# A change to a kernel

A Trainium2 kernel in raw Bass. Each change is traced through the code before it is run; then its result is given, and at the end why.

## The inputs

From the reference program:

~~~python
D_MODEL = 1024
BATCH = 1
SEQ = 256
DEPTH = 2
N_MIXERS = 2
N_HEADS = 16
HEAD_DIM = D_MODEL // N_HEADS
BLOCK_Q = 128
POOL_WINDOWS = (2, 4, 8, 16)
N_POOL_GROUPS = len(POOL_WINDOWS)
POOL_GROUP = D_MODEL // N_POOL_GROUPS
D_FF = 2816
PLE_DIM = 256
EPS = 1e-6
CHUNK = 64
Q_BLOCK = 128
ROPE_THETA = 10000.0
LN_EPS = 1e-5
RMS_EPS = 1e-6
DN_ALPHA = (2 * DEPTH) ** 0.25
DN_BETA = (8 * DEPTH) ** -0.25
N_MLA = (DEPTH + 1) // 2
N_DSA = DEPTH // 2
MLA_HEADS = 8
MLA_NOPE = 128
MLA_ROPE = 64
MLA_V = 128
MLA_Q_RANK = 384
MLA_KV_RANK = 256
MLA_IN = MLA_Q_RANK + MLA_KV_RANK + MLA_ROPE
DSA_HEADS = 8
DSA_HEAD_DIM = D_MODEL // DSA_HEADS
IDX_HEADS = 8
IDX_DIM = 64
DSA_TOPK_MAX = 256
DSA_HD = DSA_HEADS * DSA_HEAD_DIM
DSA_IN = 3 * DSA_HD + IDX_HEADS * IDX_DIM + IDX_DIM + IDX_HEADS
PEER_HEADS = 8
PEER_NKEYS = 128
PEER_EXPERTS = PEER_NKEYS * PEER_NKEYS
PEER_QDIM = 256
PEER_TOPK = 16
PEER_TOK_BLOCK = 128
_drawn_inputs = setup_inputs
def setup_inputs(seed=0):
    out = dict(first_inputs(seed))
    for name, value in second_inputs(seed + 1).items():
        if name != "x":
            out[name + "_2"] = value
    return out
def setup_inputs(seed=0):
    import zlib
    import numpy as np
    out = dict(_drawn_inputs(seed))
    spreads = {}
    factors = {'q_norm': 3.008,
     'k_norm': 3.19,
     'norm_ple': 3.528,
     'mla_q_norm_2': 8.0,
     'mla_kv_norm_2': 8.0}
    for name, (base, spread) in spreads.items():
        noise = np.random.default_rng([zlib.crc32(name.encode()), seed]).standard_normal(out[name].shape)
        drawn = base * np.exp(spread * noise) if base else spread * noise
        out[name] = __import__('jax').numpy.asarray(drawn.astype(out[name].dtype))
    for name, factor in factors.items():
        out[name] = (out[name] * factor).astype(out[name].dtype)
    return out
~~~

## The kernel

This version passes the check below. Parts that the changes do not touch are left out, as marked.

~~~python
import numpy as np
from contextlib import ExitStack, contextmanager
import concourse.bass as bass
from concourse import mybir
F32 = mybir.dt.float32
F32R = mybir.dt.float32r
U32 = mybir.dt.uint32
ALU = mybir.AluOpType
ACT = mybir.ActivationFunctionType
AX_X = mybir.AxisListType.X
P = 128
D = 1024
T = 256
TB = T // P
HALVES = 2
PARTS = TB * HALVES
KD = D // P
DEPTH = 2
# ... lines 19 to 22 left out
EPS, LN_EPS = 1e-6, 1e-5
# ... lines 24 to 28 left out
NK = 128
K16 = 16
UNIT = 1024
RAW, SPLIT = 6, 4
# ... lines 33 to 35 left out
TURN = 12
RING = 6
HOT = 4
QUERY_TURN, KEY_TURN = 1, 6
IDENT, IOTA, HALF, ONE, QG, KG, G_MLA = 0, 128, 256, 257, 258, 259, 260
G_NORM = 265
G_LN = G_NORM + 8 * KD
N_CONST = G_LN + 2 * DEPTH * 2 * KD
# ... lines 44 to 49 left out
A_XN, A_SQ = 28672, 30720
# ... lines 51 to 79 left out
    at = 0
# ... lines 81 to 92 left out
    for at in FFN_AT:
# ... lines 94 to 102 left out
ROW_RING, DIAG_RING, GROUP = 9, 8, 2
# ... lines 104 to 114 left out
    at = 0
# ... lines 116 to 122 left out
BEST_AT = [next(u for u in range(len(TOPK)) if (5, n) in TOPK[u]) for n in range(ITEMS)]
EXP_AT = {BEST_AT[n] + (1 if n else 2): n for n in range(ITEMS)}
# ... lines 125 to 130 stand in the diff
PAIRED_GROUPS = (PICKS - SINGLES) // GROUP
E_INDEX, E_DIAG, E_ROWS, E_XP = 6144, 6400, 7424, 25856
Q_EARLY = 5
FIRST_CHAIN = {5: (0, 1), 6: (2, 3), 7: (4, 5), 8: (6,)}
class Tally:
    def __init__(self, eng, start=()):
        self.eng, self.at, self.step, self.i = eng, dict(start), {}, None
    def value(self, sem):
        v = self.at.get(sem.name, 0)
        return v if self.i is None else v + self.step.get(sem.name, 0) * self.i
    def after(self, sem, n=1):
        self.at[sem.name] = self.at.get(sem.name, 0) + n
        return self.value(sem)
    skip = after
# ... lines 145 to 147 left out
        self.step = {s.name: n for s, n in steps}
# ... lines 149 to 155 left out
        self.i, self.step = None, {}
def program(nc, stream, x_in_dram, consts, stickc, poolc, scalec, ropec, lnc, subkeys, out):
    with ExitStack() as ctx:
# ... lines 159 to 169 left out
        act_hi, act_lo = act_both[:, 0], act_both[:, 1]
# ... lines 171 to 176 left out
        def sem(name):
            return ctx.enter_context(nc.semaphore(name))
        x = sb("x", [P, TB, D])
        cst = sb("cst", [P, N_CONST])
        zero = sb("zero", [1, P], F32R)
        small = sb("small", [P, 96])
# ... lines 183 to 187 left out
        ps = ctx.enter_context(nc.psum_tensor("ps", [P, 8, 512], F32))
# ... lines 189 to 191 left out
        unit_used = sem("unit_used")
        x_in = [sem(f"x_in{b}") for b in range(TB)]
        consts_in, stick_in, pool_in, rope_in, ln_in, subkeys_in = (
# ... lines 195 to 206 left out
        dve_step = sem("dve_step")
        x_ready = sem("x_ready")
# ... lines 209 to 214 stand in the diff
        rstd_ready = sem("rstd_ready")
        scale_ready = sem("scale_ready")
        rows_ready = sem("rows_ready")
        turned = sem("turned")
        turned_hi = sem("turned_hi")
        act_ready = sem("act_ready")
# ... lines 221 to 259 left out
        eh_ready = sem("eh_ready")
# ... lines 261 to 276 left out
        ident = cst[:, IDENT:IDENT + P]
# ... lines 278 to 282 left out
        def blk(at, n, w=T):
# ... lines 284 to 287 left out
        xT = blk(A_XN, KD)
# ... lines 289 to 323 left out
        gate_cells = nc.dram_tensor("gate_cells", [NK * NK * T, 1], F32)
        token = sb("token", [P, TB])
        cell, experts = hot[:, 0, :].bitcast(U32), hot[:, 1, :]
        both_rows = nc.dram_tensor("both_rows", [NK * NK, 2 * D], F32)
# ... lines 328 to 377 left out
        def _(pool):
# ... lines 379 to 384 left out
            def norm(ready=rstd_ready):
                for b in range(TB):
                    power(b, 16 + b, 1, ready)
            def x_changed(n=PARTS):
                pool.wait_ge(x_ready, t.after(x_ready, n))
# ... lines 390 to 427 left out
            def load_gates(copies):
                rows = gate_cells.rearrange("(c i t) o -> c i (t o)", c=NK, i=NK)
# ... lines 430 to 462 left out
            for i in range(DEPTH):
# ... lines 464 to 470 left out
                else:
                    pool.dma_start(area(A_POOLC, 2048), poolc).then_inc(pool_in, 16)
                    pool.dma_start(area(A_SCALE, D), scalec).then_inc(pool_in, 16)
# ... lines 474 to 480 left out
                x_changed()
                norm(scale_ready)
                relayed(2 * i + 1)
                x_changed()
            for i in range(DEPTH):
# ... lines 486 to 491 stand in the diff
                    power(0, 16, 2)
# ... lines 493 to 495 left out
                if i == 1:
                    pool.wait_ge(o_done, N_PAIRS + DEPTH * H2)
# ... lines 498 to 501 left out
                if i == 1:
                    t.skip(x_ready, TB)
                if i == 1:
                    gather()
                    norm()
                    continue
# ... lines 508 to 514 stand in the diff
            units = [0]
            def step(ins):
                ins.then_inc(act_step, 1)
                act.wait_ge(act_step, t.after(act_step))
            def split(n=1):
                for _ in range(n):
                    u = units[0]
                    units[0] += 1
                    act.wait_ge(landed[u % RAW], t.after(landed[u % RAW], 16))
                    free = t.after(unit_used)
                    if u >= SPLIT:
                        act.wait_ge(unit_used, free)
                    act.activation(w_hi[:, u % SPLIT, :], raw[:, u % RAW, :], ACT.Copy).then_inc(hi_done, 1)
            def unit_steps(n):
                return [(landed[s], 16 * n // RAW) for s in range(RAW)] + [(unit_used, n)]
            def square(b, h, first=False):
# ... lines 531 to 535 left out
                act.activation(sq[:, b, half(h)], x[:, b, half(h)], ACT.Square,
                               accum_out=small[:, n:n + 1]).then_inc(stat_ready, 1)
# ... lines 538 to 541 left out
            def turned_high(gain=None, banks=range(4), at=4):
                for b in banks:
                    act.wait_ge(turned, t.after(turned))
                    if gain is None:
                        ins = act.activation(act_hi[:, 2 * b:2 * b + 2, :], ps[:, at + b, :], ACT.Copy)
                    else:
                        for k in (2 * b, 2 * b + 1):
# ... lines 549 to 564 stand in the diff
                    for k in (2 * bank, 2 * bank + 1):
                        g = G_LN + 2 * KD * n + k
                        at = T * (k % 2) + P * b
                        ins = act.activation(query_x[:, k, P * b:P * b + P], ps[:, bank, at:at + P], ACT.Identity,
                                             scale=cst[:, g:g + 1], bias=cst[:, g + KD:g + KD + 1])
                    ins.then_inc(x_turned, 1)
            def keep_turned(dst, banks, gain=1.0):
                for n, b in enumerate(banks):
                    act.wait_ge(turned, t.after(turned))
                    act.activation(dst[:, 512 * n:512 * n + 512], ps[:, b, :], ACT.Copy,
                                   scale=gain).then_inc(turned_kept, 1)
            def product_done(pending=0):
                act.wait_ge(unit_used, t.value(unit_used) + pending)
            def keep_acc(dst, s, n=D, func=ACT.Copy, roots=0, pending=0):
# ... lines 579 to 581 left out
                for b in range(TB):
                    scale = small[:, 16 + b:17 + b] if roots else 1.0
# ... lines 584 to 669 left out
            def layer_norm(blocks=range(TB)):
                for b in blocks:
                    act.wait_ge(mean_ready, t.after(mean_ready))
                    act.activation(sq[:, b, :], x[:, b, :], ACT.Square,
                                   bias=small[:, 12 + b:13 + b],
                                   accum_out=small[:, 4 + b:5 + b]).then_inc(stat_ready, 1)
# ... lines 676 to 694 left out
            def gathered():
# ... lines 696 to 713 left out
                for n in range(ITEMS):
                    units = item_units(n)
                    for g in range(K16 // GROUP):
                        pair = K16 // GROUP * n + g
# ... lines 718 to 735 left out
            for i in range(DEPTH):
# ... lines 737 to 753 left out
                else:
# ... lines 755 to 757 left out
                    for n in range(PARTS):
# ... lines 759 to 763 left out
                        act.activation(q_tok[:, b, half(h)], acc(0)[:, b, half(h)], ACT.Copy,
                                       scale=small[:, 16 + b:17 + b]).then_inc(acc_kept, 1)
# ... lines 766 to 775 left out
                for b in range(TB):
                    act.activation(sigma[:, b, :], acc(0)[:, b, :], ACT.Sigmoid,
                                   scale=small[:, 16 + b:17 + b]).then_inc(sigma_ready, 1)
            t.skip(x_ready, PARTS)
            for i in range(DEPTH):
                if i == 0:
# ... lines 782 to 788 stand in the diff
                    for b in range(TB):
                        for n, (lo, hi) in enumerate(((0, Q_RANK), (Q_RANK, 704))):
                            if (b, n) == (TB - 1, 1):
                                product_done(1)
                            else:
                                act.wait_ge(latent_part, HALVES * b + n + 1)
# ... lines 795 to 799 left out
                    act.wait_ge(turned, t.after(turned))
# ... lines 801 to 835 left out
                else:
                    relu = blk(S_RELU, 2, PAIR)
                    def relus(heads):
                        for h in heads:
                            act.wait_ge(i_done, t.after(i_done))
                            if h >= 2:
# ... lines 842 to 848 stand in the diff
                    act.wait_ge(turned, t.after(turned))
                    act.activation(area(S_KIT, T), ps[:, 2, 0:T], ACT.Copy).then_inc(turned_kept, 1)
# ... lines 851 to 861 left out
                    keep_turned(area(A_QT, 2048), range(4))
                    keep_turned(area(A_KT, 2048), range(4, 8))
# ... lines 864 to 880 stand in the diff
                        keep_scores(0)
                    keep_query(u, used)
# ... lines 883 to 888 left out
                for c in range(NK):
                    if c >= NK - ITEMS:
                        act.wait_ge(scores_taken, c - (NK - ITEMS) + 1)
                    act.wait_ge(unit_used, t.value(unit_used) + 1)
# ... lines 893 to 900 left out
                def chunk_high(c):
                    act.wait_ge(weighted, c + 1)
                    act.activation(act_hi[:, c % RING, :], keep[:, c, :], ACT.Copy).then_inc(eh_hi, 1)
                for c in range(RING):
                    chunk_high(c)
# ... lines 906 to 914 stand in the diff
            units = [0]
            relayed = [0]
            def step(ins):
                ins.then_inc(dve_step, 1)
                dve.wait_ge(dve_step, t.after(dve_step))
            def split(n=1):
                for _ in range(n):
                    u = units[0]
                    units[0] += 1
                    dve.wait_ge(hi_done, t.after(hi_done))
                    dve.tensor_tensor(w_lo[:, u % RAW, :], raw[:, u % RAW, :],
                                      w_hi[:, u % SPLIT, :].bitcast(F32), ALU.subtract).then_inc(lo_done, 1)
            def product_done(pending=0):
                dve.wait_ge(unit_used, t.at[hi_done.name] + pending - SPLIT)
            def inverse_root(b, squares, eps):
                dve.tensor_scalar(small[:, b:b + 1], squares, 1.0 / D, eps, ALU.mult,
                                  ALU.add).then_inc(var_ready, 1)
                dve.wait_ge(rstd_ready, t.after(rstd_ready))
            def turned_low(gain=None, at=4):
                for b in range(4):
                    dve.wait_ge(turned_hi, t.after(turned_hi))
                    if gain is None:
                        ins = dve.tensor_tensor(act_lo[:, 2 * b:2 * b + 2, :].rearrange("p k t -> p (k t)"),
                                                ps[:, at + b, :],
                                                act_hi[:, 2 * b:2 * b + 2, :].rearrange("p k t -> p (k t)").bitcast(F32),
                                                ALU.subtract)
# ... lines 941 to 943 left out
                    ins.then_inc(act_ready, 1)
# ... lines 945 to 955 stand in the diff
                step(dve.tensor_tensor(small[:, at:at + 1], small[:, at:at + 1], small[:, at + 1:at + 2], ALU.add))
                dve.tensor_scalar(small[:, b:b + 1], small[:, at:at + 1], 1.0 / D, EPS, ALU.mult,
                                  ALU.add).then_inc(var_ready, 1)
            def early_norm(g, pending, first=False, at=4):
# ... lines 960 to 1130 left out
            def residual(b, h, c):
                step(dve.scalar_tensor_tensor(x[:, b, c], x[:, b, c], ALPHA, acc(0)[:, b, c], ALU.mult, ALU.add,
                                              accum_out=small[:, 8 + HALVES * b + h:9 + HALVES * b + h]))
            def mean(b):
                at = 8 + HALVES * b
# ... lines 1136 to 1163 stand in the diff
                early_norm(4 * i, SPLIT if i == 0 else 3, i == 0, 0 if i else 4)
                ffn()
# ... lines 1166 to 1190 left out
                for n in range(PARTS):
# ... lines 1192 to 1195 left out
                    dve.tensor_tensor(x[:, b, c], sq[:, b, c], x[:, b, c], ALU.add).then_inc(x_ready, 1)
            for i in range(DEPTH):
                if i == 0:
# ... lines 1199 to 1207 stand in the diff
                    dve.wait_ge(turned_hi, t.after(turned_hi))
                    low_with_gain(0, ps[:, 2, 0:T], G_MLA)
                    low_with_gain(1, ps[:, 2, T:2 * T], G_MLA).then_inc(act_ready, 1)
                    dve.wait_ge(turned_hi, t.after(turned_hi))
                    low_with_gain(2, ps[:, 3, 0:T], G_MLA).then_inc(act_ready, 1)
# ... lines 1213 to 1232 left out
                    dve.wait_ge(rstd_ready, t.after(rstd_ready))
# ... lines 1234 to 1236 left out
                    rope(heads_of(M_ROT, H2, ROPE), heads_of(M_QR, H2, ROPE), heads_of(M_RA, H2, ROPE),
                         heads_of(M_RB, H2, ROPE), tables, 32).then_inc(rows_ready, 1)
                    dve.wait_ge(turned_hi, t.after(turned_hi))
                    low_with_gain(3, ps[:, 2, 0:T], G_MLA)
                    low_with_gain(4, ps[:, 2, T:2 * T], G_MLA).then_inc(act_ready, 1)
                    split(3)
                    split(2)
                    split(2)
# ... lines 1245 to 1251 stand in the diff
                    wide = (S_ROPE + 512, S_ROPE + 640)
                    i_tok = tok(S_I, 584)
                    kid = tok(S_KID, P)
                    rope(heads_of(S_IROT, H2, IDX), heads_of(S_I, H2, IDX, 584), heads_of(S_RA, H2, IDX),
                         heads_of(S_RB, H2, IDX), tables, 32)
                    step(rope(kid[:, :, 0:IDX].unsqueeze(2), heads_of(S_I, 1, IDX, 584, 512),
# ... lines 1258 to 1264 stand in the diff
                    relu, score = blk(S_RELU, 2, PAIR), area(S_IDX, PAIR)
                    def index_score(heads):
                        for h in heads:
                            dve.wait_ge(relu_done, t.after(relu_done))
                            for b, (lo, hi) in enumerate(((0, P), (P, PAIR))):
# ... lines 1270 to 1286 left out
                    rope(heads_of(S_KROT, H2, P), heads_of(A_K, H2, P), heads_of(S_RA, H2, P),
                         heads_of(S_RB, H2, P), wide, 64).then_inc(rows_ready, 1)
# ... lines 1289 to 1296 left out
                    t.skip(acc_kept)
                    step(dve.tensor_scalar(sel, work, TAKEN / 2, NEG, ALU.is_gt, ALU.mult))
# ... lines 1299 to 1310 stand in the diff
                            room[:, X_P0:X_P0 + 2 * T].rearrange("p (k a) -> p k a", a=K16),
                            room[:, X_I1:X_I1 + 2 * K16])
# ... lines 1313 to 1331 left out
                def first8_at(n):
                    p1, _, _, _, _ = scratch(n)
# ... lines 1334 to 1342 left out
                def second8(n):
                    p1, _, _, _, _ = scratch(n)
# ... lines 1345 to 1347 left out
                def second8_at(n):
                    p1, ca, _, _, _ = scratch(n)
# ... lines 1350 to 1354 left out
                def best8(n):
                    _, ca, cb, _, _ = scratch(n)
# ... lines 1357 to 1360 left out
                def best16(n):
                    _, _, cb, _, _ = scratch(n)
# ... lines 1363 to 1369 left out
                def decode(n):
                    _, _, _, eq, key = scratch(n)
# ... lines 1372 to 1552 left out
                def chunk_low(c):
                    dve.wait_ge(eh_hi, c + 1)
                    dve.tensor_tensor(act_lo[:, c % RING, :], keep[:, c, :], act_hi[:, c % RING, :].bitcast(F32),
                                      ALU.subtract).then_inc(eh_ready, 1)
# ... lines 1557 to 1560 left out
                weigh_chunk(RING + 1)
                for c in range(NK - RING):
                    split()
# ... lines 1564 to 1571 stand in the diff
            units = [0]
            def unit():
                pe.wait_ge(lo_done, t.after(lo_done))
                units[0] += 1
                return units[0] - 1
            def mm3(dst, lhs, rhs, first, last, **kw):
                pe.matmul(dst, lhs[0], rhs[0], start=first, stop=False, **kw)
                pe.matmul(dst, lhs[0], rhs[1], start=False, stop=False, **kw)
                return pe.matmul(dst, lhs[1], rhs[0], start=False, stop=last, **kw)
            def w(s, lo, n):
# ... lines 1582 to 1589 stand in the diff
                    for b in range(TB):
                        lhs = a(at + k, P * b, P)
                        for lo in range(0, n, 512):
                            m = min(512, n - lo)
                            ins = mm3(ps[:, 4 * set_ + 2 * b + lo // 512, 0:m], lhs, w(s, lo, m), k == 0,
                                      k == n_units - 1)
                            if by_part is not None and k == n_units - 1 and (b, lo) != (TB - 1, 512):
                                ins.then_inc(by_part, 1)
# ... lines 1598 to 1603 stand in the diff
                        ins = pe.transpose(ps[:, bank, T * n + P * b:T * n + P * b + P], src[:, b, :], ident)
                ins.then_inc(turned, 1)
            def turn_rows(src, banks):
                for n, bank in enumerate(banks):
# ... lines 1608 to 1613 stand in the diff
                                       x[:, b, P * k:P * k + P], ident)
                    if k % 2:
                        ins.then_inc(turned, 1)
            def turn_by_halves(src, ready=None, before=0, loaded=None, at=4):
                for b in range(TB):
                    if loaded is not None:
                        pe.wait_ge(loaded[b], 16)
                    for k in range(KD):
                        if ready is not None and k % (KD // HALVES) == 0:
                            pe.wait_ge(ready, before + HALVES * b + k // (KD // HALVES) + 1)
                        ins = pe.transpose(ps[:, at + k // 2, T * (k % 2) + P * b:T * (k % 2) + P * b + P],
                                           src[:, b, P * k:P * k + P], ident)
                        if b == TB - 1 and k % 2:
                            ins.then_inc(turned, 1)
            def norm(src=sq):
                turn_by_halves(src, rows_ready, t.value(rows_ready))
# ... lines 1630 to 1635 stand in the diff
                              start=True, stop=False, skip_group_check=True)
            def ffn():
                def features(bank, fresh=False):
                    s = unit()
                    for k in range(KD):
                        if fresh and k % 2 == 0:
                            pe.wait_ge(act_ready, t.after(act_ready))
                        high, low = w(s, P * k, P)
                        pe.matmul(ps[:, bank, :], high, act_both[:, :, k, :], start=k == 0, stop=k == KD - 1,
                                  skip_group_check=True)
                        ins = pe.matmul(ps[:, bank, T:2 * T], low, act_hi[:, k, :], start=False, stop=k == KD - 1,
                                        skip_group_check=True)
# ... lines 1648 to 1651 left out
                def down(s, last=False):
                    pe.wait_ge(h_lo_ready, t.after(h_lo_ready))
                    slot = unit()
                    for b in range(TB):
                        lhs = h_hi[:, s, P * b:P * b + P], h_lo[:, s, P * b:P * b + P]
                        for h in range(HALVES):
                            ins = mm3(ps[:, 2 * b + h, :], lhs, w(slot, 512 * h, 512), False, last,
                                      skip_group_check=True)
# ... lines 1660 to 1679 left out
            def stick_breaking():
                pe.wait_ge(turned_kept, t.after(turned_kept, 4))
                pe.wait_ge(terms_ready, 1)
                def logits(p):
                    if p >= 4:
                        pe.wait_ge(act_ready, t.after(act_ready))
                    for h in range(2):
                        z, r = logit(p)[:, h, :], slice(64 * h, 64 * h + 64)
                        pe.matmul(z[:, 0:T], kT[r, p, 0:P], qT[r, p, 0:T], start=True, stop=False, skip_group_check=True)
                        ins = pe.matmul(z[:, T:PAIR], kT[r, p, P:T], qT[r, p, P:T], start=False, stop=False,
                                        skip_group_check=True)
# ... lines 1691 to 1698 left out
                def mix(p):
                    pe.wait_ge(w_exp, p + 1)
                    for h in range(2):
# ... lines 1702 to 1705 left out
                        ins = pe.matmul(o[:, 1, :], v_tok[:, 1, v], e[:, T:PAIR], start=False, stop=True,
                                        skip_group_check=True)
# ... lines 1708 to 1763 left out
            for i in range(DEPTH):
# ... lines 1765 to 1785 left out
                else:
# ... lines 1787 to 1789 left out
                    for bank in range(4):
                        if bank % 2 == 0:
                            pe.wait_ge(acc_kept, t.after(acc_kept, 3 if bank == 0 else 1))
                        for n in range(2):
                            c = slice(P * (2 * bank + n), P * (2 * bank + n) + P)
                            dst = ps[:, 4 + bank, T * n:T * n + T]
# ... lines 1796 to 1800 left out
                    for b in range(TB):
                        for g in range(4):
                            if b == 0:
                                pe.wait_ge(act_ready, t.after(act_ready))
                            dst = ps[:, 2 * b + g // 2, T * (g % 2):T * (g % 2) + T]
# ... lines 1806 to 1817 left out
                for b in range(TB):
                    for h in range(HALVES):
# ... lines 1820 to 1822 left out
                        if (b, h) != (TB - 1, HALVES - 1):
                            ins.then_inc(part_done, 1)
                ins.then_inc(unit_used, 3)
                pe.wait_ge(sigma_ready, t.after(sigma_ready, TB))
            t.skip(x_ready, PARTS * (4 * DEPTH - 1))
            for i in range(DEPTH):
                if i == 0:
# ... lines 1830 to 1836 stand in the diff
                    c = [c_tok[:, :, P * k:P * k + P] for k in range(5)]
                    pe.wait_ge(acc_kept, t.after(acc_kept))
# ... lines 1839 to 1841 left out
                    pe.wait_ge(act_ready, t.after(act_ready))
# ... lines 1843 to 1846 left out
                    ins.then_inc(unit_used, 1)
                    pe.wait_ge(act_ready, t.after(act_ready))
# ... lines 1849 to 1882 left out
                else:
                    qiT, kiT = blk(S_IT, 4), area(S_KIT, T)
                    def turn_indexer():
                        pe.wait_ge(acc_kept, t.after(acc_kept))
                        pe.wait_ge(rows_ready, t.after(rows_ready))
# ... lines 1888 to 1896 left out
                                                kiT[r, 0:keys], start=True, stop=True)
                            ins.then_inc(i_done, 1)
# ... lines 1899 to 1905 stand in the diff
                    pe.wait_ge(relu_done, t.after(relu_done, 4))
                    rows(1, KD, fresh=False)
                    pe.wait_ge(acc_kept, t.after(acc_kept))
                    pe.wait_ge(rows_ready, t.after(rows_ready))
                    turn_rows(tok(S_QROT, D), range(4))
                    pe.wait_ge(acc_kept, t.after(acc_kept))
                    pe.wait_ge(rows_ready, t.after(rows_ready))
# ... lines 1913 to 1919 stand in the diff
                    s = unit()
                    for k in range(KD):
                        if k in then:
                            then[k]()
                        if fresh and k % 2 == 0:
                            pe.wait_ge(act_ready, t.after(act_ready))
                        ins = mm3(ps[:, 4 + bank, 0:T], w(s, P * k, P), a(k), k == 0, k == KD - 1)
                    ins.then_inc(unit_used, 1)
# ... lines 1928 to 1963 left out
                def rows_gathered():
# ... lines 1965 to 1993 left out
                    for n in range(ITEMS):
                        units = item_units(n)
                        for g in range(K16 // GROUP):
                            pair = K16 // GROUP * n + g - 1
# ... lines 1998 to 2019 left out
                with t.loop(NK // TURN - 1, [(lo_done, TURN), (work_kept, TURN)]):
                    for j in range(TURN):
                        pe.wait_ge(work_kept, t.after(work_kept))
                        expert_features(j % 4)
                for j in range(NK % TURN):
# ... lines 2025 to 2045 stand in the diff
def _blocks(w):
    return w.reshape(-1, P, w.shape[1])
# ... lines 2048 to 2136 left out
    for at, dim in ((0, ROPE), (512, P)):
# ... lines 2138 to 2173 left out
~~~

## The check

Each version is built for the chip and then run in the instruction-level simulator with its race detector on. The run must end, and the outputs must be finite and agree with the reference within bounds. A version can fail by a data race, a semaphore race, a deadlock, NaN or inf, wrong values, a read of memory that it has not written, or a refusal by the build. The simulator fills memory that was never written with NaN and refuses most reads of bytes that still belong to an earlier tile.

## Change 1, to the kernel above

~~~diff
--- before.py
+++ after.py
@@ -125,6 +125,7 @@
 SEARCHED = max(u for u in range(len(TOPK)) if TOPK[u])
 GAINS_AT, FINISH_AT = SEARCHED + 1, SEARCHED + 5
 GATE_RING = 4
+TAIL, DSA_TAIL = 2, 3
 SINGLES = 8
 GROUPS = [range(p, p + GROUP) for p in range(0, PICKS - SINGLES, GROUP)] + [range(p, p + 1)
                                                                               for p in range(PICKS - SINGLES, PICKS)]
@@ -209,6 +210,7 @@
         stat_ready = sem("stat_ready")
         mean_ready = sem("mean_ready")
         part_done = sem("part_done")
+        first_pair_read = sem("first_pair_read")
         pool_part = sem("pool_part")
         latent_part = sem("latent_part")
         var_ready = sem("var_ready")
@@ -486,6 +488,7 @@
                 at = M_ROPE if i == 0 else S_ROPE
                 pool.dma_start(area(at, ROPE_COLS), ropec).then_inc(rope_in, 16)
                 if i == 1:
+                    x_changed(TB)
                     pool.dma_start(pad[:, :], lnc[2 * i]).then_inc(ln_in, 16)
                 if i == 0:
                     power(2, 18, 2)
@@ -508,7 +511,6 @@
                 scatter_gates()
                 load_gates(range(COPIES_MLA, COPIES_MLA + COPIES_UP))
                 norm()
-                x_changed(TB)
         @block.scalar
         def _(act):
             t = Tally(act, {unit_used.name: -SPLIT})
@@ -549,16 +551,30 @@
                             ins = act.activation(act_hi[:, k, :], ps[:, at + b, (k % 2) * T:(k % 2) * T + T],
                                                  ACT.Copy, scale=cst[:, gain + k:gain + k + 1])
                     ins.then_inc(turned_hi, 1)
+            def scaled_pair(dst, n, pair, lo, hi):
+                act.wait_ge(turned, t.after(turned))
+                for k in (2 * pair, 2 * pair + 1):
+                    g = G_LN + 2 * KD * n + k
+                    ins = act.activation(dst[:, k, lo:hi], ps[:, 4 + pair, (k % 2) * T + lo:(k % 2) * T + hi],
+                                         ACT.Identity, scale=cst[:, g:g + 1], bias=cst[:, g + KD:g + KD + 1])
+                return ins
             def turned_ln(n):
-                for b in range(4):
-                    act.wait_ge(turned, t.after(turned))
-                    for k in (2 * b, 2 * b + 1):
-                        g = G_LN + 2 * KD * n + k
-                        ins = act.activation(xT[:, k, :], ps[:, 4 + b, (k % 2) * T:(k % 2) * T + T], ACT.Identity,
-                                             scale=cst[:, g:g + 1], bias=cst[:, g + KD:g + KD + 1])
-                    step(ins)
-                    act.activation(act_hi[:, 2 * b:2 * b + 2, :], xT[:, 2 * b:2 * b + 2, :],
-                                   ACT.Copy).then_inc(turned_hi, 1)
+                for pair in range(4):
+                    scaled_pair(act_hi, n, pair, 0, T).then_inc(turned_hi, 1)
+            def pair_high(pair, lo=0, hi=T):
+                both = slice(2 * pair, 2 * pair + 2)
+                act.activation(act_hi[:, both, lo:hi], xT[:, both, lo:hi], ACT.Copy).then_inc(turned_hi, 1)
+            def turned_ln_apart(n):
+                scaled_pair(xT, n, 0, 0, P).then_inc(first_pair_read, 1)
+                act.wait_ge(first_pair_read, 1)
+                pair_high(0, 0, P)
+                split()
+                step(scaled_pair(xT, n, 0, P, T))
+                pair_high(0, P, T)
+                for pair in range(1, 4):
+                    step(scaled_pair(xT, n, pair, 0, T))
+                    pair_high(pair)
+                    split(2 if pair == 2 else 1)
             def turned_whole(n, b):
                 for bank in range(4):
                     act.wait_ge(turned, t.after(turned))
@@ -782,7 +798,7 @@
                     turned_high(at=0)
                     split(3)
                 else:
-                    turned_ln(1)
+                    turned_ln_apart(1)
                 if i == 0:
                     c_tok = tok(M_C, 704)
                     split(KD - 1)
@@ -842,7 +858,7 @@
                                 act.wait_ge(relu_used, t.after(relu_used))
                             act.activation(relu[:, h % 2, :], ps[:, 4 + h % 4, 0:PAIR],
                                            ACT.Relu).then_inc(relu_done, 1)
-                    split(KD)
+                    split(KD - 3)
                     keep_acc(tok(S_I, 584), 0, 584)
                     split(4)
                     keep_turned(area(S_IT, 1024), range(2))
@@ -864,17 +880,18 @@
                     attention(S_SM, S_PT)
                 if i == 1:
                     split(KD - SPLIT)
-                    layer_norm()
+                    layer_norm([0])
                     turned_whole(2 * i, 0)
+                    layer_norm([1])
                     first_block()
                     turned_whole(2 * i, 1)
                     gathered()
                     layer_norm([1])
                     continue
-                split(KD - 1)
+                split(KD - TAIL)
                 layer_norm()
-                split()
                 turned_ln(2 * i)
+                split(TAIL)
                 used = t.value(unit_used)
                 for u in range(2 * H2):
                     if u == 2:
@@ -906,9 +923,8 @@
                 for c in range(NK - RING):
                     split()
                     chunk_high(c + RING)
-                split(RING - 1)
+                split(RING - TAIL)
                 layer_norm()
-                split()
         @block.vector
         def _(dve):
             t = Tally(dve)
@@ -945,11 +961,30 @@
             def low_with_gain(k, src, gain):
                 return dve.scalar_tensor_tensor(act_lo[:, k, :], src, cst[:, gain + k:gain + k + 1],
                                                 act_hi[:, k, :].bitcast(F32), ALU.mult, ALU.subtract)
-            def turned_ln():
-                for b in range(4):
+            def pair_low(pair, lo=0, hi=T):
+                both = slice(2 * pair, 2 * pair + 2)
+                dve.tensor_tensor(act_lo[:, both, lo:hi], xT[:, both, lo:hi], act_hi[:, both, lo:hi].bitcast(F32),
+                                  ALU.subtract).then_inc(act_ready, 1)
+            def turned_ln(n):
+                for pair in range(4):
                     dve.wait_ge(turned_hi, t.after(turned_hi))
-                    dve.tensor_tensor(act_lo[:, 2 * b:2 * b + 2, :], xT[:, 2 * b:2 * b + 2, :],
-                                      act_hi[:, 2 * b:2 * b + 2, :].bitcast(F32), ALU.subtract).then_inc(act_ready, 1)
+                    for k in (2 * pair, 2 * pair + 1):
+                        g = G_LN + 2 * KD * n + k
+                        ins = dve.tensor_scalar(xT[:, k, :], ps[:, 4 + pair, (k % 2) * T:(k % 2) * T + T],
+                                                cst[:, g:g + 1], cst[:, g + KD:g + KD + 1], ALU.mult, ALU.add)
+                    step(ins)
+                    pair_low(pair)
+            def first_low():
+                dve.wait_ge(turned_hi, t.after(turned_hi))
+                pair_low(0, 0, P)
+            def turned_ln_apart():
+                split()
+                dve.wait_ge(turned_hi, t.after(turned_hi))
+                pair_low(0, P, T)
+                for pair in range(1, 4):
+                    dve.wait_ge(turned_hi, t.after(turned_hi))
+                    pair_low(pair)
+                    split(2 if pair == 2 else 1)
             def variance(b):
                 dve.wait_ge(stat_ready, t.after(stat_ready, HALVES))
                 at = 8 + HALVES * b
@@ -1136,28 +1171,40 @@
                 step(dve.tensor_tensor(small[:, at:at + 1], small[:, at:at + 1], small[:, at + 1:at + 2], ALU.add))
                 dve.tensor_scalar(small[:, 12 + b:13 + b], small[:, at:at + 1], -1.0 / D, None,
                                   ALU.mult).then_inc(mean_ready, 1)
-            def layer_norm(pending=1):
-                for n in range(PARTS):
+            def layer_norm(pending=1, first_at_once=False, between=None):
+                def summed(n):
                     b, c = part(n, pending)
                     residual(b, n % HALVES, c)
-                    if n % HALVES == HALVES - 1:
-                        mean(b)
-                dve.wait_ge(mean_ready, t.after(mean_ready, TB))
-                for b in range(TB):
+                def variance_of(b):
                     dve.wait_ge(stat_ready, t.after(stat_ready))
-                    inverse_root(b, small[:, 4 + b:5 + b], LN_EPS)
+                    dve.tensor_scalar(small[:, b:b + 1], small[:, 4 + b:5 + b], 1.0 / D, LN_EPS, ALU.mult,
+                                      ALU.add).then_inc(var_ready, 1)
+                def scale(b, between=None):
+                    dve.wait_ge(mean_ready, t.after(mean_ready))
+                    dve.wait_ge(rstd_ready, t.after(rstd_ready))
                     for h in range(HALVES):
                         dve.tensor_scalar(x[:, b, half(h)], x[:, b, half(h)], small[:, 12 + b:13 + b],
                                           small[:, 16 + b:17 + b], ALU.add, ALU.mult).then_inc(rows_ready, 1)
+                        if h == 0 and between is not None:
+                            between()
+                summed(0)
+                summed(1)
+                mean(0)
+                summed(2)
+                variance_of(0)
+                if first_at_once:
+                    scale(0)
+                summed(3)
+                mean(1)
+                if not first_at_once:
+                    scale(0)
+                variance_of(1)
+                scale(1, between)
             def finish_block(b, loaded, value):
                 dve.wait_ge(loaded, value)
                 xb = x[:, b, :]
                 step(dve.tensor_tensor(xb, xb, ln_g, ALU.mult))
                 dve.tensor_tensor(xb, xb, ln_b, ALU.add).then_inc(x_ready, 1)
-            def finish_x():
-                t.after(ln_in, 16)
-                for b in range(TB):
-                    finish_block(b, ln_in, t.value(ln_in))
             step(dve.memset(zero[:, :].bitcast(F32), 0.0))
             dve.memset(hot[:, :, :], 0.0).then_inc(blank_ready, 1)
             for i in range(DEPTH):
@@ -1199,9 +1246,7 @@
                     turned_low(at=0)
                     split(3)
                 else:
-                    turned_ln()
-                    split()
-                    finish_x()
+                    turned_ln_apart()
                 if i == 0:
                     c_tok = tok(M_C, 704)
                     split(KD - 1)
@@ -1245,7 +1290,9 @@
                     t.skip(acc_kept, 3)
                     attention(M_SM, area(M_ROPE + 128, PAIR), [small[:, 22 + b:23 + b] for b in range(TB)])
                 else:
-                    split(KD)
+                    split(KD - 3)
+                    t.after(ln_in, 16)
+                    finish_block(0, ln_in, t.value(ln_in))
                     dve.wait_ge(acc_kept, t.after(acc_kept))
                     dve.wait_ge(rope_in, t.after(rope_in, 16))
                     tables = (S_ROPE, S_ROPE + 64)
@@ -1258,7 +1305,9 @@
                               heads_of(S_RA + 1024, 1, IDX), heads_of(S_RB + 1024, 1, IDX), tables, 32))
                     dve.tensor_scalar(i_tok[:, :, 576:584], i_tok[:, :, 576:584], (H2 * IDX) ** -0.5, None, ALU.mult)
                     dve.tensor_copy(kid[:, :, IDX:P], kid[:, :, 0:IDX]).then_inc(rows_ready, 1)
-                    split(KD)
+                    split(2)
+                    finish_block(1, ln_in, t.value(ln_in))
+                    split(KD - 2)
                     dve.wait_ge(acc_kept, t.after(acc_kept))
                     rope(heads_of(S_QROT, H2, P), heads_of(A_Q, H2, P), heads_of(S_RA, H2, P),
                          heads_of(S_RB, H2, P), wide, 64).then_inc(rows_ready, 1)
@@ -1299,12 +1348,12 @@
                     attention(S_SM, sel, P ** -0.5)
                 if i == 1:
                     split(KD - SPLIT)
-                    layer_norm(pending=SPLIT)
+                    layer_norm(pending=SPLIT, first_at_once=True)
                 else:
-                    split(KD - 1)
-                    layer_norm()
-                    turned_ln()
-                    split()
+                    split(KD - TAIL)
+                    layer_norm(pending=TAIL)
+                    turned_ln(2 * i)
+                    split(TAIL)
                 def scratch(n):
                     room = area(E_ROWS + 2 * D * (ROW_RING - 1), 2 * D) if (i, n) == (1, 0) else pad
                     return (room[:, X_P1:X_P1 + T], room[:, X_CA:X_CA + T], room[:, X_CB:X_CB + T],
@@ -1564,8 +1613,8 @@
                     if c + RING + 2 < NK:
                         weigh_chunk(c + RING + 2)
                     chunk_low(c + RING)
-                split(RING - 1)
-                layer_norm()
+                split(RING - TAIL)
+                layer_norm(TAIL, between=first_low)
         @block.tensor
         def _(pe):
             t = Tally(pe)
@@ -1582,8 +1631,8 @@
                 return w_hi[:, s % SPLIT, lo:lo + n], w_lo[:, s % RAW, lo:lo + n]
             def a(k, lo=0, n=T):
                 return act_hi[:, k, lo:lo + n], act_lo[:, k, lo:lo + n]
-            def rows(set_, n_units, n=D, fresh=True, at=0, then={}, by_part=None, late=()):
-                for k in range(n_units):
+            def rows(set_, n_units, n=D, fresh=True, at=0, then={}, by_part=None, late=(), tail=0, skip=0):
+                for k in range(skip, n_units - tail):
                     if (fresh and k % 2 == 0) or k in late:
                         pe.wait_ge(act_ready, t.after(act_ready))
                     s = unit()
@@ -1598,6 +1647,17 @@
                     ins.then_inc(unit_used, 1)
                     if k in then:
                         then[k]()
+                last_units([(at + k, unit()) for k in range(n_units - tail, n_units)], by_part, set_)
+            def last_units(pairs, by_part, set_=0, **kw):
+                for b in range(TB if pairs else 0):
+                    for h in range(HALVES):
+                        for n, (k, s) in enumerate(pairs):
+                            ins = mm3(ps[:, 4 * set_ + 2 * b + h, :], a(k, P * b, P), w(s, 512 * h, 512), False,
+                                      n == len(pairs) - 1, **kw)
+                            if (b, h) == (TB - 1, HALVES - 1):
+                                ins.then_inc(unit_used, 1)
+                        if (b, h) != (TB - 1, HALVES - 1):
+                            ins.then_inc(by_part, 1)
             def turn(blocks, bank):
                 for n, src in enumerate(blocks):
                     for b in range(TB):
@@ -1608,6 +1668,8 @@
                     turn([src[:, :, P * k:P * k + P] for k in (2 * n, 2 * n + 1)], bank)
             def turn_block(b):
                 for k in range(KD):
+                    if (b, k) == (0, KD - HALVES):
+                        pe.wait_ge(mean_ready, TB * (2 * DEPTH - 1))
                     if k % (KD // HALVES) == 0:
                         pe.wait_ge(rows_ready, t.after(rows_ready))
                     ins = pe.transpose(ps[:, k // 2, T * (k % 2) + P * b:T * (k % 2) + P * b + P],
@@ -1630,6 +1692,27 @@
                 t.skip(rows_ready, PARTS)
             def late_norm(changes, at=4):
                 turn_by_halves(x, x_ready, PARTS * (changes - 1), at=at)
+            def turn_first_pair_apart():
+                for b in range(TB):
+                    for k in range(KD):
+                        if k % (KD // HALVES) == 0:
+                            pe.wait_ge(rows_ready, t.after(rows_ready))
+                        if (b, k) == (1, 0):
+                            pe.wait_ge(first_pair_read, 1)
+                        ins = pe.transpose(ps[:, 4 + k // 2, T * (k % 2) + P * b:T * (k % 2) + P * b + P],
+                                           x[:, b, P * k:P * k + P], ident)
+                        if k == 1 or (b and k % 2):
+                            ins.then_inc(turned, 1)
+            def first_units_apart(n):
+                s = [unit() for _ in range(TAIL)]
+                for b in range(TB):
+                    pe.wait_ge(act_ready, t.after(act_ready))
+                    for k in range(TAIL):
+                        for lo in range(0, n, 512):
+                            m = min(512, n - lo)
+                            ins = mm3(ps[:, 2 * b + lo // 512, 0:m], a(k, P * b, P), w(s[k], lo, m), k == 0, False)
+                        if b:
+                            ins.then_inc(unit_used, 1)
             def open_acc():
                 for b in range(4):
                     pe.matmul(ps[:, b, :], zero[0:1, :], zero[0:1, :].unsqueeze(1).broadcast_to([1, 4, P]),
@@ -1830,7 +1913,7 @@
                     turn_by_halves(x, x_ready, t.value(x_ready), at=0)
                     t.skip(x_ready, PARTS)
                 else:
-                    norm(x)
+                    turn_first_pair_apart()
                 if i == 0:
                     c_tok, krd = tok(M_C, 704), tok(M_KRD, P)
                     rows(1, KD, 704, by_part=latent_part)
@@ -1899,7 +1982,8 @@
                     def first_logits():
                         pe.wait_ge(acc_kept, t.after(acc_kept))
                         logits(range(4))
-                    rows(0, KD, 584)
+                    first_units_apart(584)
+                    rows(0, KD, 584, skip=TAIL)
                     rows(1, KD, fresh=False, then={3: turn_indexer})
                     pe.wait_ge(turned_kept, t.after(turned_kept, 3))
                     rows(0, KD, fresh=False, then={3: first_logits, 5: lambda: logits(range(4, H2))})
@@ -1913,7 +1997,7 @@
                     turn_rows(tok(S_KROT, D), range(4, 8))
                     pe.wait_ge(turned_kept, t.after(turned_kept, 8))
                     attention(S_SM, S_PT, lambda h: ((kT[:, h, :], qT[:, h, :]),))
-                rows(0, KD, fresh=False, by_part=part_done)
+                rows(0, KD, fresh=False, by_part=part_done, tail=DSA_TAIL if i else TAIL)
                 if i == 0:
                     norm(x)
                 def expert_features(bank, fresh=False, then={}):
@@ -2025,21 +2109,22 @@
                     pe.wait_ge(work_kept, t.after(work_kept))
                     expert_features(j % 4)
                 open_acc()
-                def expert_down(j, last=False):
+                def expert_down(j):
                     pe.wait_ge(eh_ready, t.after(eh_ready))
                     s = unit()
                     for b in range(TB):
                         for h in range(HALVES):
-                            ins = mm3(ps[:, 2 * b + h, :], a(j, P * b, P), w(s, 512 * h, 512), False, last,
+                            ins = mm3(ps[:, 2 * b + h, :], a(j, P * b, P), w(s, 512 * h, 512), False, False,
                                       skip_group_check=True)
-                            if last and (b, h) != (TB - 1, HALVES - 1):
-                                ins.then_inc(part_done, 1)
                     ins.then_inc(unit_used, 1)
                 with t.loop(NK // TURN, [(lo_done, TURN), (eh_ready, TURN)]):
                     for j in range(TURN):
                         expert_down(j % RING)
-                for j in range(NK % TURN):
-                    expert_down(j % RING, j == NK % TURN - 1)
+                for j in range(NK % TURN - TAIL):
+                    expert_down(j % RING)
+                pe.wait_ge(eh_ready, t.after(eh_ready, TAIL))
+                last_units([(j % RING, unit()) for j in range(NK % TURN - TAIL, NK % TURN)], part_done,
+                           skip_group_check=True)
 def _columns(w, chunk=P):
     k, n = w.shape
     return w.reshape(k // P, P, n // chunk, chunk).transpose(2, 1, 0, 3).reshape(n // chunk, P, -1)
~~~

### Trace

1. The hunks in order.
 - Constants TAIL=2 and DSA_TAIL=3. New semaphore `first_pair_read`.
 - Pool: `x_changed(TB)` moves from the end of the program to before the `lnc[2 * i]` load into `pad` at i=1.
 - Scalar: `turned_ln` writes act_hi straight from PSUM banks 4–7. `turned_ln_apart`, `scaled_pair` and `pair_high` are new. Split counts change: KD to KD-3, KD-1 to KD-TAIL, RING-1 to RING-TAIL. At the end of i=1, `layer_norm([0])`, `turned_whole(2 * i, 0)`, `layer_norm([1])`.
 - Vector: `turned_ln(n)`, `pair_low`, `first_low`, `turned_ln_apart`, reordered `layer_norm`, and `finish_block` moved among the splits.
 - Tensor: `rows(tail, skip)`, `last_units`, a `mean_ready` wait in `turn_block`, `turn_first_pair_apart`, `first_units_apart`, the expert tail.

2. Unit counts, first layer-0 expert tail into layer 1. Scalar formerly did split(RING-1)=5, layer_norm, split(), then turned_ln(1). Now it does split(4), layer_norm, then `turned_ln_apart`: one split, then 1+2+1 over pairs 1, 2, 3, total 5, then `split(KD - 3)`=5. Old total: 5+1+8=14. New: 4+5+5=14. Vector: RING-TAIL=4, `turned_ln_apart` 1+4=5, `split(KD - 3)`=5: 14. The old vector side had 5, 1 and 8. Equal.

3. Is the split ring safe when scalar runs ahead? Scalar's split of unit u waits for unit_used of u-SPLIT. At the expert tail the two last units u0, u0+1 raise unit_used only at the end of `last_units`. Scalar split(4) at that point finishes the phase's last unit N-1, which needs unit_used through N-5; available. The split inside `turned_ln_apart` is unit N and needs unit N-4, an ordinary expert unit. The next, after pair 1, is N+1 needing N-3; then N+2 and N+3 need N-2 and N-1, the tail. The tail completes without layer_norm, so nothing is circular.
 Then N+4 (pair 3) needs unit N used. PE's `first_units_apart` takes N and N+1, and its second block waits act_ready for pair 0's second half, which vector posts after `turned_hi`. Both come before pair 1. No cycle.

4. NK % TURN = 128 % 12 = 8. The loop now covers 120, then six units, then j=6, 7. `j % RING` gives 0 and 1, matching slots 120%6=0, so j=6 maps to 0. The eh_ready wait of TAIL=2 on the chunks is right. In `last_units` the index k reaches `a(k, P*b, P)`, and w slot s. The waits in unit() are run for both first; lo_done for N-1 follows vector's split(4). Fine.

5. act_hi slots: does the early write of act_hi pair 0 (k=0, 1) overlap the tail's reads of slots 0 and 1? `turned_ln_apart` on scalar writes xT first, then `pair_high(0, 0, P)` into act_hi[0:2, 0:P]. Tail matmuls j=6, 7 read act_hi 0 and 1. For block 0, `turned` comes after x's block 0 rows are normalised, which need part_done for parts 0 and 1; parts 2 and 3 read a(j, P, P), columns P:T, not 0:P. Pair 0 block 0 transposes are issued on PE after `last_units` in the same queue, and their `turned` follows matmuls that complete in program order (the Trainium skill's tensor engine page says matmuls start and complete in order). So act_hi is free. `first_low` similarly waits turned_hi.

6. xT as A_XN scratch: `sq` at A_SQ is used by layer_norm's Square. xT is 8×256=2048 words from 28672 to 30720, exactly where sq begins. No overlap.
 In the layer-0 attention-end `turned_ln(2*i)`, vector writes xT from PSUM while scalar reads the same banks 4–7. Vector waits `turned_hi`, posted after scalar's read of that bank, so the same bank is not read at once; scalar is then on the next bank. A later PE write to that bank must wait for vector's read: it is after act_ready, posted by pair_low, which follows step(ins). `expert_features` with fresh waits two k at a time while writing ps[:, 4 + bank]. That is new: previously PSUM was released by turned_hi of all. expert_features(0) at k=0 waits act_ready once (pair 0), and writes bank 4, whose readers, scalar and vector pair 0, are done. Bank 5 is written by the next unit after all four act_ready. Safe.

7. `turn_first_pair_apart`. PE writes bank 4 for b=0 k=0, 1, incrementing turned at k==1 with b=0. Scalar reads bank 4 columns 0:P and 256:384 and raises first_pair_read. For b=0, PE goes on to k=2..7 on banks 5–7: not bank 4. At (1,0) it waits first_pair_read≥1. turned counts: b=0 gives 1; b=1 gives k=1, 3, 5, 7, four; total 5. Scalar waits: one plus one plus three = 5. The wait values step by one against a single PE queue. Rows_ready waits: 4 total, equal to PARTS. `norm` formerly waited through before+4 with skip; t.after steps match.
 In the layer_norm `between=first_low`, first_low waits turned_hi after scale(1)'s h=0. turned_hi needs scalar's pair_high, needing turned from b=0, needing rows_ready 1 (k=0..3). Scalar must have finished layer_norm for b=1: Square of block 1 needs mean_ready, posted by mean(1) earlier. No cycle.
 turned_hi on the vector: first_low 1, `turned_ln_apart` 1+3: 4+1=5. Scalar posts 2+3=5. act_ready: first_low 1, 1, 3 = 5. PE: `first_units_apart` 2 plus `rows(0, KD, 584, skip=2)` at k=2, 4, 6: 3. Equal.

8. `first_units_apart`: bank 2*b + lo//512 for n=584: banks 0–3, start at k==0, no stop until rows' k=7. The accumulators were read by residual of the last layer_norm before rows_ready, all parts. First matmul writes bank 0 after vector's summed reads. Bank 0 first start by k=0; k=1 adds. Good. For b=1, k==0 and 1 raise unit_used each at their last part: units N and N+1 in order. Good.

9. `mean_ready` in layer_norm. Vector now waits mean_ready per b, but mean_ready is incremented by vector itself: mean(0) then summed(2), variance_of(0), scale(0). In the `not first_at_once` path, mean(1) is issued before scale(0), so the wait `mean_ready ≥ 1` for scale(0) can be met by mean(0); both increments come from vector in order. The second wait is at 2. Is this a semaphore race for scalar? Scalar waits value by value as before.
 rstd_ready: power in Pool per b, vector waits after each. stat_ready comes from scalar. Pool's norm() runs power(b, ...) for both, waiting var_ready each; variance_of(0) precedes and scale(0) follows, no cycle. small[:,0+b] and small[:,16+b] are distinct per b.

10. In i=1's first_at_once, scale(0) posts rows_ready twice before mean(1). PE's `turn_block(0)` writes banks k//2 = 0..3, and parts 2, 3 live in banks 2, 3. k=0..3 write banks 0, 1 (columns 0:P and T:T+P), read by parts 0, 1 already. At k = KD-HALVES = 6, bank 3, it waits mean_ready ≥ 2*(3)=6. But k=4, 5 write bank 2, which holds part 2 (b=1, h=0: 2*1+0=2). Is part 2 read? summed(2) precedes variance_of(0) and scale(0) with a step wait, and rows_ready follows. Closed. Bank 3, part 3: mean(1) follows summed(3). The layer norms that use mean_ready: attention 0, expert 0, attention 1 give 6 at that point, 2*DEPTH-1=3. Earlier layers do not use it (the ffn phase uses variance, not mean), so the total holds.
 Scalar: `layer_norm([0])`, `turned_whole(2, 0)` waits turned four times, the fourth from k=7, after mean_ready 6, which vector raises without scalar beyond stat for b=0. Vector: variance_of(0) needs scalar's Square of block 0, done. Vector's summed(3) then mean(1). No cycle.
 Does sq block use clash? The b index differs.

11. part_done in `rows(0, KD, by_part=part_done, tail=3)`: the loop runs k=0..4, its by_part condition needs k==7, never met. last_units posts three by_part and three unit_used. `part(n, pending)` left out; layer_norm(pending=SPLIT=4) for i=1 is unchanged. Its product_done target is hi_done count + pending - SPLIT. Scalar's split(KD-SPLIT)=4 before and the remaining four? In i=1, split(4) on vector and scalar with pending SPLIT: the four others were split earlier. PE's unit_used target is total then. With tail units' increments: (1,1) parts post per unit as each finishes; the last is the last one. Good. For i=0, split(KD-2)=6 with pending=TAIL=2: scalar has split 6; the other split(TAIL) comes after turned_ln. But rows(0, KD) needs all 8 units' lo_done in `last_units` before parts post. The old code did split(KD-1), layer_norm(pending=1) and then split(); the old row likewise needed eight units, so one unit had been split ahead, or the pending is the next phase's unit.

12. Which is it? Layer-0 old pattern: hi_done count + pending - SPLIT as unit_used target: t.at[hi_done] counts vector splits, and unit_used initial on scalar is -SPLIT. Vector: target = splits + pending - SPLIT, with unit_used counted in units used. Splits done S, target S+1-4: so units used = S-3, meaning three units have been split ahead of the end. So earlier splits ran ahead by SPLIT, as at i=1 where split(KD-SPLIT)=4 is matched with pending 4 (target S). For pending=1, three ahead; after split(KD-2), two ahead, target S+2-4=S-2. Consistent: all eight units are split, then two of the next phase.
 So in expert-tail terms, N in step 3 shifts: split(4) ends two units ahead, not at N-1. Redone: let E be the phase's end. After chunk loops plus RING-TAIL=4, splits reach E+2, needing unit_used through E-2, i.e. all units but the last two tail units. Served. `turned_ln_apart`'s first split is E+2, needing unit E-2, the first tail unit: fine. The next is E+3, needing E-1: fine. Then pair 2 splits E+4, E+5 need units E, E+1, used by first_units_apart b=1, which waits act_ready twice, from pair 0. Pair 3's split E+6 needs unit E+2, which PE runs in rows k=2 after act_ready pair 1, from vector. Vector's split order: split() first, E+2, then pair 0 high, pair 1, split one E+3, pair 2, split two. Vector pair 1 needs no E+4. No cycle.

13. w_lo uses RAW=6 slots; vector's writing w_lo[E+2] overwrites slot of E-4, covered by hi_done's wait on unit E-2. Good. But vector's split() at the head of `turned_ln_apart` follows scale(1), and scalar posted it after pair_high(0,0,P), whose inputs vector gave earlier. Fine.

14. finish_block timing. `finish_block(0)` writes x block 0 after split(KD-3); x block 0 transposes were read by PE earlier: lo_done splits E+7.. require unit_used of E+3 or later, hence after the transposes. Block 1 too. ln_in wait is met when Pool loads `pad`, and pool now waits x_changed(TB), x_ready from both finish_blocks, before reloading pad with lnc[2]. The order at Pool i=1: rope DMA first, then x_changed, then pad. Vector needs rope_in only, loaded before. finish_block(1) comes after split(2), whose units are scalar's split(4) following keep_acc. Scalar's own waits do not depend on pool there. Before, the second lnc load came before the vector's first finish, or into another region; the new guard orders it by x_ready. But is the ln_in value one DMA? `t.after(ln_in, 16)` for the earlier load in left-out lines; the passing code used the same value. In the old order pad reload preceded x_changed, with ln_in 32 possible while vector waited 16: the diff removes that if so.

15. Does scalar or Pool use pad between? Pool's `norm()`/power after x_changed in i=1 wait var_ready for later steps; any power(…) that vector needs before finish_block(1) would deadlock, and vector issues none between. x_ready skips: Pool's later gather path does t.skip(x_ready, TB), unchanged.

16. Layer 0 attention end: `turned_ln(0)` scalar then split(2): splits E+2, E+3 need units E-2, E-1: served. Vector likewise. xT written by vector here: previous xT readers? keep_query etc. come later; act region A_XN may hold attention data, but the old scalar wrote xT at the same point, after the same turned. Scalar computes act_hi by Identity to F32R from PSUM; vector computes scale*x+bias with two roundings against the fused one, a difference of ulp absorbed in lo. `keep_query` reading is in left-out lines.

17. Weighing. Counts of turned, turned_hi, act_ready and units agree; ring dependencies close. The riskiest access is `turn_block(0)` into banks 2–3 beside block 1's residual, closed by summed(2) before rows_ready and the mean_ready wait of 6. Next is act_hi slots 0–1 under the expert tail, closed by PE order through `turned`. The forecast is a pass, with doubt left for the pad order and left-out lines.

Verdict before the run: it passes the check (chance of passing: 77 in 100).

### Result

The version passed the check. It also gave the right result on a Trainium2 chip.

## Why change 1 passed

A near version failed with a data race:

~~~text
PsumBankConflict: PSUM bank conflict (core 0): PE WRITE(ps) and the earlier DVE READ(ps) both use PSUM bank 3, partitions 0-31, and nothing orders them: the earlier instruction is DVE instruction #2569 and engine PE is only synchronized with DVE instructions through #2568.
[cut]
~~~

From that version to this one:

~~~diff
--- before.py
+++ after.py
@@ -1669,4 +1669,6 @@
             def turn_block(b):
                 for k in range(KD):
+                    if (b, k) == (0, KD - HALVES):
+                        pe.wait_ge(mean_ready, TB * (2 * DEPTH - 1))
                     if k % (KD // HALVES) == 0:
                         pe.wait_ge(rows_ready, t.after(rows_ready))
~~~

The riskiest place is the early normalisation of block 0 in the last layer. `layer_norm(pending=SPLIT, first_at_once=True)` runs `scale(0)`, which posts `rows_ready` twice, before `summed(3)`. Those increments release `turn_block(0)`, which writes bank `k // 2`. At k=4 and 5 that is bank 2, already read, since `summed(2)` and its `step` precede `scale(0)`. At k=6 and 7 it is bank 3, the bank of block 1's second half, which `summed(3)` has still to read.

The line that holds is `pe.wait_ge(mean_ready, TB * (2 * DEPTH - 1))`, taken at (0, `KD - HALVES`) = (0, 6). Its value is 2·3 = 6: two increments from each of three layer norms. The sixth is `mean(1)`, issued after `summed(3)` and its completion wait.

The near version lacks only these two lines, and its message names a PE write and an earlier DVE read of `ps` in bank 3. DVE #2569 is likely the residual of `summed(3)`; the message does not name the source line. The rule comes from the message, and the Trainium skill's PSUM page agrees: two engines must not use one bank and quadrant at once. The near version on a chip is not run.

The trace in hindsight. The forecast was right, and step 10 decided it, with the bank and the value 6.

Steps 1 and 14 are false: "from the end of the program" and "In the old order pad reload preceded x_changed". The removed `x_changed(TB)` closed the i=0 trip, so it already came before the i=1 reload of `pad`; what changed is that the rope load now precedes it. Step 14's "the second lnc load came before the vector's first finish" is false for the same reason: the old wait already put that load after both blocks were finished.

Step 3's "finishes the phase's last unit N-1" is false: `split(4)` ends two units ahead, as step 12 corrects.

Step 6's "released by turned_hi of all" is false: the printed PE wait is `act_ready`, pair by pair.

Step 9 on `power` and step 16 on `keep_query` rest on left-out lines. The pass settles the doubts over `pad` order and unit counts in the simulator.

To carry over. When a normalisation starts before all PSUM accumulators are read, map each transpose to its bank and check that a wait follows the last read of that bank, not only the readiness of the transposed rows.
